# A change to a kernel

A Trainium2 kernel in raw Bass. Each change is traced through the code before it is run; then its result is given, and at the end why.

## The inputs

From the reference program:

~~~python
D_MODEL = 1024
BATCH = 1
SEQ = 256
DEPTH = 2
N_META = 16
HEAD_DIM = 64
N_Q_HEADS = 8
N_KV_HEADS = 2
GROUP = N_Q_HEADS // N_KV_HEADS
ATTN_WIDTH = N_Q_HEADS * HEAD_DIM
KV_WIDTH = N_KV_HEADS * HEAD_DIM
WINDOW = 128
BLOCK = 128
CONV_CH = D_MODEL // 2
CONV_WIDTH = 31
N_BUCKETS = 32
MAX_DISTANCE = 128
D_FF = 2816
N_EXPERTS = 8
TOP_K = 2
D_EXPERT = 1408
N_DENSE = (DEPTH + 1) // 2
N_MOE = DEPTH // 2
ALPHA = (2 * DEPTH) ** 0.25
BETA = (8 * DEPTH) ** -0.25
LN_EPS = 1e-5
Q_END = ATTN_WIDTH
K_END = Q_END + KV_WIDTH
V_END = K_END + KV_WIDTH
GLU_END = V_END + 2 * CONV_CH
GA_END = GLU_END + D_MODEL
GC_END = GA_END + D_MODEL
IN_WIDTH = GC_END
GRID_W = 64
CTX_LEN = 256
N_MIXERS = 2
N_HEADS = 16
HEAD_DIM_2 = D_MODEL // N_HEADS
NA_KH = 8
NA_KW = 16
NA_QCB = NA_KW
NA_KCB = 2 * NA_KW
WA_KV_HEADS = 4
WA_GROUPS = N_HEADS // WA_KV_HEADS
WA_WINDOW = 128
WA_BLOCK = 128
FFN_RES = 0.5
ROPE_BASE = 10000.0
N_MOD = 9
ALPHA_2 = (2 * DEPTH) ** 0.25
NEG_INF = -1e30
def setup_inputs(seed=0):
    out = dict(first_inputs(seed))
    for name, value in second_inputs(seed + 1).items():
        if name != "x":
            out[name + "_2"] = value
    return out
def setup_inputs(seed=0):
    import zlib
    import numpy as np
    out = dict(_drawn_inputs(seed))
    spreads = {}
    factors = {'conv_b': 4.659,
     'conv_ln_g': 14.112,
     'conv_ln_b': 26.286,
     'sinks': 23.664,
     'ctx_2': 121.39,
     'b_mod_2': 7.934,
     'na_rpb_2': 64.0,
     'wa_sinks_2': 143.894,
     'rel_bias': 2.817,
     'c_ctx_2': 3.21}
    for name, (base, spread) in spreads.items():
        noise = np.random.default_rng([zlib.crc32(name.encode()), seed]).standard_normal(out[name].shape)
        drawn = base * np.exp(spread * noise) if base else spread * noise
        out[name] = __import__('jax').numpy.asarray(drawn.astype(out[name].dtype))
    for name, factor in factors.items():
        out[name] = (out[name] * factor).astype(out[name].dtype)
    return out
~~~

## The kernel

This version passes the check below. Parts that the changes do not touch are left out, as marked.

~~~python
import math
from contextlib import ExitStack, nullcontext
import numpy as np
import concourse.bass as bass
import concourse.mybir as mybir
F32 = mybir.dt.float32
F32R = mybir.dt.float32r
U32 = mybir.dt.uint32
ACT = mybir.ActivationFunctionType
ALU = mybir.AluOpType
AX_X = mybir.AxisListType.X
P = 128
D = 1024
KC = D // P
NMETA, SEQ, CTX = 16, 256, 256
L1 = NMETA + SEQ
T2 = SEQ + CTX
# ... lines 18 to 21 left out
HD = 64
SCALE = HD ** -0.5
D_EXP = 1408
KH = D_EXP // P
# ... lines 26 to 29 left out
TAPS = 31
# ... lines 31 to 36 stand in the diff
RAW_SLOTS = 4
# ... lines 38 to 41 left out
U_ROW, U_AT = 320, 48
# ... lines 43 to 49 left out
MOD_STEPS = 2 * 9 * D // 256
MOD_EXPERTS = 6
MOD_PER_EXPERT = MOD_STEPS // MOD_EXPERTS
BW = 400
RPB_R, RPB_C = 15, 31
RPB_LEN = 16 * RPB_R * RPB_C
C_ID, C_PERM, C_COS, C_SIN = 0, 128, 256, 512
C_NAM, C_WAM, C_IOTA, C_END = 768, 832, 1344, 1352
# ... lines 58 to 64 left out
V_BM = V_DW + 2 * KCV * TAPS
# ... lines 66 to 101 left out
    def __init__(self, name, prev, kinds, cols, steps=None):
        self.name, self.prev, self.next, self.kinds, self.cols, self.steps = name, prev, None, kinds, cols, steps
        self.n = len(kinds)
        self.first = self.a0 = self.d0 = 0
        if prev is not None:
            prev.next = self
            self.first, self.a0, self.d0 = prev.first + prev.n, prev.evacs("a"), prev.evacs("d")
        self.p0, self.pieces = self.piece(0, 0), PIECES * self.n
# ... lines 110 to 121 left out
    def evacs(self, kind, s=None):
        d = self.kinds[:s].count("d")
        return self.d0 + d if kind == "d" else self.a0 + len(self.kinds[:s]) - d
# ... lines 125 to 157 left out
    ph = {}
    prev = None
    def add(name, kinds, cols=None, steps=None):
# ... lines 161 to 174 left out
    add_steps("naqkv", "a", linear_steps(eight * 2 + list(range(8, 12)), [LAT] * 8 + [CTXT] * 8 + [BOTH] * 4))
# ... lines 176 to 178 left out
    add_steps("waqkv", "a", linear_steps(list(range(6)) + [4, 5], [LAT] * 6 + [CTXT] * 2))
# ... lines 180 to 184 left out
    def __init__(self, ph, name, half, source, host, first, var, rstd, make):
        self.name, self.half, self.source, self.host, self.first = name, half, ph[source], ph[host], first
        self.q = self.ORDER.index((name, half))
        self.c0 = (LAT, CTXT)[half][0]
        self.t = slice(half * SEQ, half * SEQ + SEQ)
        self.mean, self.centre, self.var, self.rstd, self.make = 0, {0: (0, KC)}, var, rstd, make
        self.squares = {0: (0, 4), 1: (4, KC)}
        self.layer, self.idx = {"b1": (0, 0), "2a0": (0, 3), "2n0": (0, 6), "2b0": (1, 0), "2a1": (1, 3)}[name]
        self.table = ["2a0", "2n0", "2b0", "2a1", "b1"].index(name)
        self.gcol = {"2a0": V_B, "2n0": V_B + 16, "2b0": V_B + 32, "2a1": V_B + 48, "b1": V_LN2 + 16}[name]
    def base(self, c=0):
# ... lines 196 to 208 left out
    last = {n: ph[n].n - KH - KC for n in ("fa0", "fb0", "fa1")}
# ... lines 210 to 215 left out
    def __init__(self, sem):
        self.sem, self.n, self.off = sem, 0, 0
    def inc(self, ins, by=1):
        self.n += by
        ins.then_inc(self.sem, by)
        return ins
    @property
    def value(self):
        return self.n + self.off
def build(nc, ins, out):
    ph = plan()
# ... lines 227 to 232 left out
    ctx = ExitStack()
    with ctx:
        def sb(name, shape, dt=F32, where=None):
            return (where or ctx).enter_context(nc.sbuf_tensor(name, shape, dt))
        def sem(name):
            return ctx.enter_context(nc.semaphore(name))
# ... lines 239 to 245 left out
        UH2, UL2 = [t[:, U_AT:U_AT + KC * T2].rearrange("p (k t) -> p k t", k=KC) for t in (UHF, ULF)]
        TMP = sb("TMP", [P, 4, T2])
# ... lines 248 to 250 left out
        CST = sb("CST", [P, C_END])
        VEC = sb("VEC", [P, V_END])
        MOD = sb("MOD", [P, 2, MOD_STEPS, 2])
# ... lines 254 to 260 left out
        SK2 = sb("SK2", [P, 16])
        NSK1 = sb("NSK1", [P, 2, 8])
        NSK2 = sb("NSK2", [P, 16])
        NM = sb("NM", [P, 8])
        NMX = sb("NMX", [P, 8])
        DEN = sb("DEN", [P, 8])
        ESK = sb("ESK", [P, 8])
        RDEN = sb("RDEN", [P, 8])
# ... lines 269 to 275 left out
        FREE = sb("FREE", [P, 16])
        AB = sb("AB", [P, 5, 2, 2, KC])
# ... lines 278 to 285 left out
        MTILE = [MRAW[:, :], TMP[:, :, :].rearrange("p a b -> p (a b)")]
        SIL, HT = SILHT[:, 0:2, :], SILHT[:, 2:4, :]
# ... lines 288 to 298 stand in the diff
            CONV = sb("CONV", [P, KCV, L1], where=region)
            KZ = sb("KZ", [P, 2, L1], where=region)
# ... lines 301 to 307 left out
            with ExitStack() as sub:
                Q1 = sb("Q1", [P, 5, L1], where=sub)
                B1 = [sb(f"B1_{q}", [P, 8, n], where=sub) for q, n in enumerate((NMETA, NMETA + P, L1))]
# ... lines 311 to 317 stand in the diff
        mod_rows = nc.dram_tensor("mod_rows", (4, 2, MOD_STEPS, 256), F32, kind="Internal").ap()
        na_bias = nc.dram_tensor("na_bias", (8, 2, 64, 2, 2, SEQ), F32, kind="Internal").ap()
        IDENT = CST[:, C_ID:C_ID + P]
# ... lines 321 to 327 left out
        s_pc = sem("s_pc")
# ... lines 329 to 334 left out
        s_eva = sem("s_eva")
        s_evd = sem("s_evd")
        s_ms = sem("s_ms")
        s_uh = sem("s_uh")
        s_ul = sem("s_ul")
# ... lines 340 to 351 left out
        s_dve = sem("s_dve")
        s_sc = sem("s_sc")
        s_sb = sem("s_sb")
        s_ex = sem("s_ex")
        s_tp = sem("s_tp")
        s_pt = sem("s_pt")
        s_pv = sem("s_pv")
        s_o = sem("s_o")
        s_rd = sem("s_rd")
        s_ot = sem("s_ot")
# ... lines 362 to 368 stand in the diff
        s_nb = sem("s_nb")
# ... lines 370 to 387 left out
        s_rsw = sem("s_rsw")
        s_rope = sem("s_rope")
# ... lines 390 to 403 left out
        U_BEFORE = ["win0", "ffn", "win1", "moe", "fa0", "fa0.1", "naqkv", "naqkv.1", "fb0", "fb0.1", "fa1", "fa1.1",
                    "waqkv", "waqkv.1", "fb1"]
        U_IDX = {n: k for k, n in enumerate(U_BEFORE)}
# ... lines 407 to 413 left out
        LN_BASE, base = {}, 0
# ... lines 415 to 420 left out
        SIL_BASE, base = {}, 0
# ... lines 422 to 424 left out
        HID_BASE, base = {}, 0
# ... lines 426 to 430 left out
        atts = {}
        unit = kvn = its = 0
        for name, nq, groups, inner, values in (
                ("b0", 3, 1, 4, 1), ("b1", 2, 1, 4, 1), ("na", 4, 1, 8, 8), ("wa", 2, 2, 4, 2)):
            a = atts[name] = Att()
# ... lines 436 to 442 stand in the diff
                a.layer = int(name[1])
                a.qts = [(0, NMETA), (NMETA, P), (NMETA + P, P)][-nq:]
                a.keys = [(0, NMETA), (0, NMETA + P), (0, L1)][-nq:]
                a.vt = [(0, NMETA), (NMETA, P), (NMETA + P, P)]
            else:
                a.layer = 0 if name == "na" else 1
# ... lines 449 to 464 stand in the diff
            a.hi = a.qts[-1][0] + a.qts[-1][1]
# ... lines 466 to 469 left out
        def slot_piece(p, t):
            x = PIECES * GATES_FROM + t + PIECE_SLOTS - 1
# ... lines 472 to 482 stand in the diff
            own = ([1, 0] if r == 0 else [2]) if len(a.qts) == 3 else [r]
            units = []
            for x, qt in enumerate(own):
                k0, nk = a.keys[qt]
                at = (0, 0) if x == 0 else (SEQ, 3 * P)
# ... lines 488 to 505 stand in the diff
            t = layer * 72 + idx * KC + c
# ... lines 507 to 537 left out
        def _(sp):
# ... lines 539 to 576 left out
            for i in range(DEPTH):
# ... lines 578 to 583 left out
                else:
                    for s, (_, _, k, _) in enumerate(ph["wo0"].steps[:RAW_SLOTS]):
                        load(ph["wo0"], s, ins["w_o"][0][k])
# ... lines 587 to 598 stand in the diff
                            load(ph["wo0"], s, ins["w_o"][0][k])
# ... lines 600 to 602 left out
            sp.wait_ge(s_ln, LN_BASE["2b1"] + KC)
# ... lines 604 to 606 left out
        def _(pool):
# ... lines 608 to 610 left out
            pool.memset(FREE[:, 0:1], 0.0).then_inc(s_mpc, 2)
            pool.memset(FREE[:, 1:2], 0.0).then_inc(s_mev, 2)
# ... lines 613 to 619 stand in the diff
                for qr in range(4):
                    for h in range(16):
                        src = bass.AP(tensor=rpb_rows.tensor,
                                      offset=h * RPB_R * RPB_C + (7 - qr) * RPB_C + 15,
                                      ap=[[RPB_LEN - 1, 64], [RPB_C, 4], [1, 64]])
                        dst = na_bias[h // 2, qr % 2, :, qr // 2, h % 2, :].rearrange("q (r k) -> q r k", r=4)
                        pool.dma_start(dst, src).then_inc(s_nas, 16)
            def bias_row_copies(layer):
                if layer == 0:
                    pool.wait_ge(s_brow, 4)
# ... lines 630 to 640 stand in the diff
                pool.memset(HPAD[:, :, 0:TAPS - 1], 0.0).then_inc(s_ms, 1)
                pool.wait_ge(s_ms, 4 + i)
                for half in range(2):
                    other = 1 - half
                    pool.memset(KZ[other * HD:other * HD + HD, half, :], 0.0).then_inc(s_zero, 1)
# ... lines 646 to 718 left out
            for c in range(KC):
                if c >= 4:
                    pool.wait_ge(s_ul, KC * U_IDX["fa0"] + c - 3)
                pool.tensor_scalar(TMP[:, c % 4, 0:CTX], H[:, c, L1:TALL], mod(0, 1, c, 1), mod(0, 0, c, 1),
                                   ALU.mult, ALU.add).then_inc(s_um, 1)
            for c in range(KC):
                x = H[:, c, L1:TALL]
                pool.tensor_scalar(x, x, ALPHA, None, ALU.mult).then_inc(s_hnew, 1)
            pool.wait_ge(s_ul, KC * (U_IDX["fa0"] + 1))
# ... lines 728 to 763 stand in the diff
            def piece_product(p, s, h, groups, arrives=None):
# ... lines 765 to 769 left out
                for g, x in order:
                    ps, terms, opens, closes = groups[g]
                    if arrives and g == 0:
                        pe.wait_ge(arrives[0], arrives[1][x])
                    col, mh, ml = terms[x]
# ... lines 775 to 849 left out
            def half_sum(hn, j):
# ... lines 851 to 853 left out
                if j == hn.var:
                    pe.wait_ge(s_s2p, (KC - 1) * (hn.q + 1))
                    pe.matmul(PS[7][:, 0:SEQ], ONES[:, :], TMP[:, 1, hn.t], start=True, stop=True).then_inc(s_hv, 1)
            def turned_pairs(r0, r1):
# ... lines 858 to 865 stand in the diff
                seen = []
                for s, (t, e, k, (c0, n)) in enumerate(p.steps):
# ... lines 868 to 917 left out
            def first_attention(i):
                a, p = atts[f"b{i}"], ph[f"win{i}"]
                def values():
                    pe.wait_ge(s_eva, p.evacs("a", GATES_FROM))
                    pe.wait_ge(s_evd, p.evacs("d", GATES_FROM))
                    pe.wait_ge(s_zero, 4 * (i + 1))
                    for j, (c, nt) in enumerate(a.vt):
                        last = pe.transpose(PS[6][0:nt, j * P:(j + 1) * P], Q1[:, 4, c:c + nt], IDENT)
                    last.then_inc(s_vt, 1)
                def scores(t):
                    if t >= 2:
                        pe.wait_ge(s_ex, a.unit0 + t - 1)
                    for _, it, half, qt, nk, _, at, _ in slot_units(a, t):
                        q0, nq = a.qts[qt]
                        last = pe.matmul(PS[4 + t % 2][0:nq, at:at + nk], Q1[:, it, q0:q0 + nq], KZ[:, half, 0:nk],
                                         start=True, stop=True)
                    last.then_inc(s_sc, 1)
# ... lines 935 to 947 left out
                def times_values(t):
# ... lines 949 to 953 left out
                    for y, (_, _, half, qt, _, tiles, _, to) in enumerate(units):
                        q0, nq = a.qts[qt]
                        for x, j in enumerate(tiles):
                            nt = a.vt[j][1]
# ... lines 958 to 962 left out
                def slot(t):
# ... lines 964 to 969 left out
                    if 0 <= t - 3 < SLOTS:
                        times_values(t - 3)
# ... lines 972 to 1040 stand in the diff
            pe.matmul(PS[6][0:8, 0:BW], RB[:, :], OHT[:, 0:BW], start=True, stop=True).then_inc(s_brow, 1)
# ... lines 1042 to 1073 left out
            in_steps("naqkv")
# ... lines 1075 to 1080 left out
            in_steps("waqkv")
# ... lines 1082 to 1090 left out
        def _(act):
# ... lines 1092 to 1243 left out
            def first_attention(i):
                a = atts[f"b{i}"]
                def values():
                    act.wait_ge(s_vt, a.kv0 + 1)
                    for half in range(2):
                        d = slice(half * HD, half * HD + HD)
                        act.activation(VZ[0:NMETA, half, d], PS[6][0:NMETA, d], ACT.Copy)
                        last = act.activation(VZ[:, half, P:3 * P].rearrange("p (j d) -> p j d", d=P)[:, :, d],
                                              PS[6][:, P:3 * P].rearrange("p (j d) -> p j d", d=P)[:, :, d], ACT.Copy)
                    last.then_inc(s_vs, 1)
                def exps(t):
                    act.wait_ge(s_sb, a.unit0 + t + 1)
                    for b, it, half, qt, nk, _, at, _ in slot_units(a, t):
                        nq = a.qts[qt][1]
                        act.activation(SB1[0:nq, t % 4, at:at + nk], PS[4 + t % 2][0:nq, at:at + nk], ACT.Exp,
                                       bias=NM[0:nq, b:b + 1], accum_out=DEN[0:nq, b:b + 1])
                        last = act.activation(ESK[0:nq, b:b + 1], SK1[0:nq, a.layer, 2 * it + half:2 * it + half + 1], ACT.Exp,
                                              bias=NM[0:nq, b:b + 1])
                    last.then_inc(s_ex, 1)
# ... lines 1263 to 1269 left out
                def copy_turned(t):
                    act.wait_ge(s_tp, a.unit0 + t + 1)
                    for _, _, _, qt, _, tiles, _, to in slot_units(a, t):
                        nq = a.qts[qt][1]
                        last = act.activation(PT1[0:NMETA, t % 2, to:to + nq], PS[6][0:NMETA, to:to + nq], ACT.Copy)
                        if len(tiles) > 1:
                            last = act.activation(PT1[:, t % 2, P:len(tiles) * P], PS[6][:, P:len(tiles) * P], ACT.Copy)
                    last.then_inc(s_pt, 1)
                def slot(t):
# ... lines 1279 to 1286 left out
                    if t >= 6 and t % 4 == 2:
                        it = (t - 6) // 4
                        act.wait_ge(s_pv, a.unit0 + 4 * (it + 1))
                        act.activation(AO[:, it, a.lo:a.hi], PS[7][:, a.lo:a.hi], ACT.Copy).then_inc(s_ao, 1)
# ... lines 1291 to 1354 stand in the diff
            act.wait_ge(s_vec, 16)
            norm("emb", H, H, V_EMB, 0, L1, u=plain_u("win0", 0, L1, "emb"))
            act.wait_ge(s_brow, 2)
            act.activation(BROW[:, 0:BW], PS[6][0:8, 0:BW], ACT.Copy).then_inc(s_brow, 1)
# ... lines 1359 to 1388 left out
                def rounded_out(it0, it1):
                    for it in range(it0, it1):
                        act.wait_ge(s_ao, 4 * i + it + 1)
                        act.activation(UH1[:, it, c0:c0 + n], AO[:, it, c0:c0 + n], ACT.Copy).then_inc(s_ath, 1)
# ... lines 1393 to 1433 left out
            in_steps("naqkv", qkv_copies("naqkv"))
# ... lines 1435 to 1438 left out
            in_steps("waqkv", qkv_copies("waqkv"))
# ... lines 1440 to 1447 left out
        def _(dve):
            own = Tally(s_dve)
# ... lines 1450 to 1466 stand in the diff
                dve.wait_ge(s_hi, p.piece(s, h) + 1)
                dve.tensor_tensor(WL[slot][:, 0:hi - lo], RAW[:, p.raw(s), lo:hi],
                                  WH[slot][:, 0:hi - lo].bitcast(F32), ALU.subtract).then_inc(s_lo, 1)
            def ahead(p, s, pieces=range(PIECES)):
                later = p.step_ahead(s)
# ... lines 1472 to 1643 left out
            def first_attention(i):
# ... lines 1645 to 1654 left out
                def biased(t):
                    dve.wait_ge(s_sc, a.unit0 + t + 1)
                    units = slot_units(a, t)
                    for _, it, half, qt, nk, _, at, _ in units:
                        nq = a.qts[qt][1]
                        ps = PS[4 + t % 2][0:nq, at:at + nk]
# ... lines 1661 to 1670 left out
                    last.then_inc(s_sb, 1)
                return normalised, biased
            def rotated(r0, r1):
# ... lines 1674 to 1743 stand in the diff
# ... lines 1744 to 1880 left out
    both = np.stack([g, u], 2).reshape(e, KC, P, 2, KH, P)
# ... lines 1882 to 1956 left out
~~~

## The check

Each version is built for the chip and then run in the instruction-level simulator with its race detector on. The run must end, and the outputs must be finite and agree with the reference within bounds. A version can fail by a data race, a semaphore race, a deadlock, NaN or inf, wrong values, a read of memory that it has not written, or a refusal by the build. The simulator fills memory that was never written with NaN and refuses most reads of bytes that still belong to an earlier tile. The race detector takes semaphore waits and drains, with what follows from them, as order. Queue order serves between TensorE's matmuls and transposes, except in the row-tile case below; on another engine it does not order a compute instruction's write after an earlier compute instruction's read, whatever the distance. It also counts as data races, when nothing orders them, two engines on one PSUM bank and 32-partition quadrant, reads included; two matmuls from different row tiles of one tiling mode into one bank and quadrant; and two Pool instructions in which different Q7 cores both read or both write the same 16 partitions, the cores being counted from each operand's start partition. A wait on an engine's compute instruction covers its earlier compute instructions. Most reads of SBUF or PSUM bytes last written under another tensor's name are refused, padding included.

## Change 1, to the kernel above

~~~diff
--- before.py
+++ after.py
@@ -31,6 +31,7 @@
 GATES_FROM = 7
 ROPE = [8, 9, 0, 1, 2, 3, 4, 5, 6, 7]
 ROPE_STEPS = {5: (0, 2), 6: (2, 4), 7: (4, 6)}
+ROPE_EARLY = 6
 SLOTS = 16
 NBUCK = 32
 NEG = -1e30
@@ -288,11 +289,9 @@
         CBB = [t[:, :].rearrange("p (t e c) -> p t e c", t=2, e=2) for t in (STD, RSTD)]
         with ExitStack() as region:
             QKV = sb("QKV", [P, 24, T2], where=region)
-            NB = sb("NB", [P, 2, 2, SEQ], where=region)
-            QS2 = sb("QS2", [P, 2, T2], where=region)
             SB2 = sb("SB2", [P, 4, T2], where=region)
-            PT2 = sb("PT2", [P, 2, T2], where=region)
-            OS2 = sb("OS2", [P, 4, P], where=region)
+            PT2 = sb("PT2", [P, 4, T2], where=region)
+            OS2 = sb("OS2", [P, 2, 4, P], where=region)
         with ExitStack() as region:
             SG = sb("SG", [P, 16, L1], where=region)
             HPAD = sb("HPAD", [P, KCV, TAPS - 1 + L1], where=region)
@@ -311,7 +310,8 @@
             with ExitStack() as sub:
                 MIXH = sb("MIXH", [P, KC, U_ROW], F32R, sub)
                 MIXL = sb("MIXL", [P, KC, U_ROW], F32R, sub)
-        PS = [ctx.enter_context(nc.psum_tensor(f"PS{b}", [P, 512], F32)) for b in range(8)]
+        PSA = ctx.enter_context(nc.psum_tensor("PS", [P, 8, 512], F32))
+        PS = [PSA[:, b, :] for b in range(8)]
         bias_row = nc.dram_tensor("bias_row", (8, 1, 2 * BW), F32, kind="Internal").ap()
         bias_rows = nc.dram_tensor("bias_rows", (8, P, 2 * BW), F32, kind="Internal").ap()
         rpb_rows = nc.dram_tensor("rpb_rows", (64, RPB_LEN), F32, kind="Internal").ap()
@@ -362,7 +362,6 @@
         s_ath = sem("s_ath")
         s_atl = sem("s_atl")
         s_zero = sem("s_zero")
-        s_stq = sem("s_stq")
         s_vt = sem("s_vt")
         s_vs = sem("s_vs")
         s_nbd = [sem(f"s_nbd{h}") for h in range(2)]
@@ -436,7 +435,7 @@
             a.name, a.groups, a.inner, a.values = name, groups, inner, values
             a.units = 2 * nq
             a.unit0, a.it0, a.kv0 = unit, its, kvn
-            unit += SLOTS if name[0] == "b" else a.units * groups * inner
+            unit += SLOTS if name[0] == "b" else nq * groups * inner
             its += groups * inner
             kvn += values
             if name[0] == "b":
@@ -449,16 +448,11 @@
                 a.qts = [(0, P), (P, P), (2 * P, P), (3 * P, P)][:nq]
                 a.keys = [(0, T2), (0, T2), (SEQ, CTX), (SEQ, CTX)][:nq]
                 a.vt = [(j * P, P) for j in range(4)]
-                a.qs, a.sbf, a.pt, a.os = QS2, SB2, PT2, OS2
                 first_v = 16 if name == "na" else 10
-                a.vsrc = a.vdst = [QKV[:, first_v + v, :] for v in range(values)]
-                if name == "na":
-                    a.keysof = lambda it, grp, c0, n: QKV[:, bass.ds(8 + it, 1), c0:c0 + n].rearrange("p a t -> p (a t)")
-                    a.valuesof = lambda it, grp, nt, col: QKV[0:nt, bass.ds(16 + it, 1), col:col + HD]\
-                        .rearrange("p a t -> p (a t)")
-                else:
-                    a.keysof = lambda it, grp, c0, n: QKV[:, 8 + grp, c0:c0 + n]
-                    a.valuesof = lambda it, grp, nt, col: QKV[0:nt, 10 + grp, col:col + HD]
+                a.vsrc = [QKV[:, first_v + v, :] for v in range(values)]
+                a.chunk = (lambda it: it) if name == "na" else (lambda it: it // 4)
+                a.key0, a.value0 = 8, first_v
+                a.total = nq * groups * inner
                 a.uh, a.ul = UH2, UL2
             a.sink = name != "na"
             a.lo = a.qts[0][0]
@@ -472,11 +466,9 @@
             return (p, *divmod(x, PIECES)) if x < p.pieces else (p.next, *divmod(x - p.pieces, PIECES))
         def multiplied(eng, p, s):
             eng.wait_ge(s_pc, p.piece(s, PIECES - 1) + 1)
-        def unit_of(a, u):
-            half, qt = divmod(u, len(a.qts))
+        def seen_by(a, qt):
             k0, nk = a.keys[qt]
-            tiles = [j for j, (c, n) in enumerate(a.vt) if c >= k0 and c + n <= k0 + nk]
-            return half, qt, k0, nk, tiles
+            return k0, nk, [j for j, (c, n) in enumerate(a.vt) if c >= k0 and c + n <= k0 + nk]
         def slot_units(a, t):
             it, r = divmod(t, 4)
             half, r = divmod(r, 2)
@@ -488,18 +480,14 @@
                 tiles = [j for j, (c, n) in enumerate(a.vt) if c + n <= nk]
                 units.append((2 * (t % 4) + x, it, half, qt, nk, tiles) + at)
             return units
-        def freed(a, it, u, ring):
-            base = a.unit0 + it * a.units
-            if u >= ring:
-                return base + u - ring + 1
-            return base - a.units + max(v for v in range(a.units) if v % ring == u) + 1
-        def later_unit(a, it, u, more):
-            if u < a.units:
-                return it, u
-            return (it + 1, u - a.units) if more else None
-        def reach(eng, sm, value):
-            if not (isinstance(value, int) and value <= 0):
-                eng.wait_ge(sm, value)
+        def value_at(a, v):
+            return len(a.qts) * (v - 2) + 3
+        def out_at(a, it):
+            return len(a.qts) * (it + 1) + 1
+        def turned_bank(r):
+            return PS[1 + 2 * (r % 2)][:, 0:SEQ] if r < ROPE_EARLY else PS[7][:, SEQ:T2]
+        def window_bias_of(it):
+            return TMP[:, 2 * (it % 2):2 * (it % 2) + 2, :]
         def vec(col, n=1):
             return VEC[:, col:col + n]
         def mod(layer, idx, c, s):
@@ -587,12 +575,12 @@
                 if i == 0:
                     a = atts["na"]
                     sp.wait_ge(s_nas, 16 * 64)
-                    sp.wait_ge(s_pc, ph["naqkv"].p0)
-                    with sp.Fori(0, a.inner) as it:
-                        for half in range(2):
-                            sp.wait_ge(s_sb, a.unit0 + it * a.units - a.units + half * len(a.qts) + 2)
-                            sp.dma_start(NB[:, :, half, :], na_bias[it][:, :, :, half, :].rearrange("r q a k -> (r q) a k"))\
-                                .then_inc(s_nbd[half], 16)
+                    sp.wait_ge(s_ul, KC * (U_IDX["naqkv.1"] + 1))
+                    for it in range(a.inner):
+                        if it >= 2:
+                            sp.wait_ge(s_sb, a.unit0 + len(a.qts) * (it - 2) + 2)
+                        sp.dma_start(window_bias_of(it), na_bias[it].rearrange("r q a h k -> (r q) a (h k)"))\
+                            .then_inc(s_nbd[it % 2], 16)
                 if i == 0:
                     for s, (_, _, k, _) in enumerate(ph["wo0"].steps):
                         if s >= RAW_SLOTS:
@@ -613,7 +601,6 @@
             pool.memset(FREE[:, 2:3], 0.0).then_inc(s_mr[0], 16)
             pool.memset(FREE[:, 3:4], 0.0).then_inc(s_mr[1], 16)
             pool.memset(FREE[:, 4:5], 0.0).then_inc(s_ot, 8)
-            pool.memset(FREE[:, 5:6], 0.0).then_inc(s_stq, 16)
             def window_bias():
                 pool.dma_start(rpb_rows, ins["na_rpb"].to_broadcast([64, RPB_LEN])).then_inc(s_rpb, 16)
                 pool.wait_ge(s_rpb, 16)
@@ -630,11 +617,6 @@
                     pool.dma_start(bias_row.rearrange("h a w -> h (a w)"), BROW[:, :]).then_inc(s_browd, 16)
                     pool.wait_ge(s_browd, 16)
                     pool.dma_start(bias_rows, bias_row.to_broadcast([8, P, 2 * BW])).then_inc(s_browd, 16)
-            def stage_queries(a, it, half, src, c0, n):
-                reach(pool, s_sc, a.unit0 + it * a.units - (0 if half else a.units // 2))
-                r = slice(HD * half, HD * half + HD)
-                pool.tensor_copy(a.qs[r, half, 0:n], src[r, bass.ds(it, 1), c0:c0 + n]
-                                 .rearrange("p a t -> p (a t)")).then_inc(s_stq, 1)
             for i in range(DEPTH):
                 if i == 1:
                     pool.wait_ge(s_pc, ph["win1"].p0)
@@ -728,36 +710,13 @@
             two_halves("b1")
             two_halves("2a0")
             a = atts["na"]
-            pool.wait_ge(s_evd, ph["naqkv"].d0)
-            pool.wait_ge(s_stq, 2 * a.it0)
-            pool.memset(QS2[:, :, :], 0.0).then_inc(s_zero, 1)
-            pool.wait_ge(s_eva, ph["naqkv"].evacs("a"))
-            pool.wait_ge(s_zero, 9)
-            with pool.Fori(0, a.inner) as it:
-                for half in range(2):
-                    pool.wait_ge(s_nbd[half], (it + 1) * 16)
-                    pool.wait_ge(s_stq, 2 * (a.it0 + it) + half)
-                    mask = CST[:, C_NAM:C_NAM + 64].rearrange("p (a k) -> p a k", a=1).to_broadcast([P, 4, 64])
-                    for qt in range(2):
-                        nbv = NB[:, qt, half, :].rearrange("p (r k) -> p r k", r=4)
-                        last = pool.tensor_tensor(nbv, nbv, mask, ALU.add)
-                    last.then_inc(s_nb, 1)
-                    pool.wait_ge(s_nb, 2 * it + half + 1)
-                    stage_queries(a, it, half, QKV, 0, T2)
-            pool.wait_ge(s_stq, 2 * atts["wa"].it0)
+            mask = CST[:, C_NAM:C_NAM + 64].rearrange("p (a k) -> p a k", a=1).to_broadcast([P, 16, 64])
+            for it in range(a.inner):
+                pool.wait_ge(s_nbd[it % 2], 16 * (it // 2 + 1))
+                nbv = window_bias_of(it).rearrange("p a (r k) -> p (a r) k", k=64)
+                pool.tensor_tensor(nbv, nbv, mask, ALU.add).then_inc(s_nb, 1)
             for name in ("2n0", "2b0", "2a1"):
                 two_halves(name)
-            a = atts["wa"]
-            pool.wait_ge(s_evd, ph["waqkv"].d0)
-            pool.wait_ge(s_stq, 2 * a.it0)
-            pool.memset(QS2[:, :, :], 0.0).then_inc(s_zero, 1)
-            pool.wait_ge(s_zero, 10)
-            for grp in range(a.groups):
-                pool.wait_ge(s_rope, (6, 10)[grp])
-                with pool.Fori(0, a.inner) as i:
-                    for half in range(2):
-                        stage_queries(a, i + grp * a.inner, half, QKV, 0, SEQ)
-            pool.wait_ge(s_stq, 2 * (a.it0 + a.groups * a.inner))
             modulate("fb1", "2n1", 1, 6, SEQ)
         @block.tensor
         def _(pe):
@@ -858,8 +817,8 @@
                 for r in range(r0, r1):
                     pe.wait_ge(s_eva, ph["waqkv"].evacs("a", ROPE[r] // 2 + 1))
                     if r >= 2:
-                        pe.wait_ge(s_rope, r - 1)
-                    pe.matmul(PS[1 + 2 * (r % 2)][:, 0:SEQ], CST[:, C_PERM:C_PERM + P], QKV[:, ROPE[r], 0:SEQ],
+                        pe.wait_ge(s_rope, r - 1 if r < ROPE_EARLY else r)
+                    pe.matmul(turned_bank(r), CST[:, C_PERM:C_PERM + P], QKV[:, ROPE[r], 0:SEQ],
                               start=True, stop=True).then_inc(s_rsw, 1)
             def in_steps(name):
                 p = ph[name]
@@ -972,69 +931,80 @@
                 return slot
             def attention(name):
                 a = atts[name]
-                def values():
-                    for v, src in enumerate(a.vsrc):
-                        if v >= 2:
-                            pe.wait_ge(s_vs, a.kv0 + v - 1)
-                        for j, (c, nt) in enumerate(a.vt):
-                            last = pe.transpose(PS[3 + v % 2][0:nt, j * P:(j + 1) * P], src[:, c:c + nt], IDENT)
-                        last.then_inc(s_vt, 1)
-                def scores(it, u, grp):
-                    half, qt, k0, nk, _ = unit_of(a, u)
-                    q0, nq = a.qts[qt]
-                    if qt == 0:
-                        pe.wait_ge(s_stq, 2 * (a.it0 + it) + half + 1)
-                    reach(pe, s_ex, freed(a, it, u, 3))
-                    pe.matmul(PS[u % 3][0:nq, 0:nk], a.qs[:, half, q0:q0 + nq], a.keysof(it, grp, k0, nk),
-                              start=True, stop=True).then_inc(s_sc, 1)
-                def turn(it, u):
-                    half, qt, k0, nk, tiles = unit_of(a, u)
-                    nq = a.qts[qt][1]
-                    pe.wait_ge(s_ex, a.unit0 + it * a.units + u + 1)
-                    reach(pe, s_pt, freed(a, it, u, 2))
-                    for x, j in enumerate(tiles):
-                        c, nt = a.vt[j]
-                        last = pe.transpose(PS[3 + u % 2][0:nt, x * P:x * P + nq],
-                                            a.sbf[0:nq, u % 4, c - k0:c - k0 + nt], IDENT[0:nq, 0:nq])
+                n = len(a.qts)
+                def value(v):
+                    if v < 2:
+                        bank = PS[4 + v]
+                    else:
+                        bank = PS[7]
+                        pe.wait_ge(s_atl, a.it0 + v - 2)
+                    for j, (c, nt) in enumerate(a.vt):
+                        last = pe.transpose(bank[:, j * P:(j + 1) * P], a.vsrc[v][:, c:c + nt], IDENT)
+                    last.then_inc(s_vt, 1)
+                def scores(g):
+                    it, qt = divmod(g, n)
+                    k0, nk, _ = seen_by(a, qt)
+                    if g >= 2:
+                        pe.wait_ge(s_ex, a.unit0 + g - 1)
+                    if name == "wa" and qt == 0 and it >= 4:
+                        pe.wait_ge(s_rope, ROPE_EARLY + it - 3)
+                    for half in range(2):
+                        r = slice(HD * half, HD * half + HD)
+                        last = pe.matmul(PS[2 * (g % 2) + half][:, 0:nk], QKV[r, it, qt * P:(qt + 1) * P],
+                                         QKV[r, a.key0 + a.chunk(it), k0:k0 + nk], start=True, stop=True)
+                    last.then_inc(s_sc, 1)
+                def turn(g):
+                    k0, nk, tiles = seen_by(a, g % n)
+                    pe.wait_ge(s_ex, a.unit0 + g + 1)
+                    if g:
+                        pe.wait_ge(s_pt, a.unit0 + g)
+                    else:
+                        pe.wait_ge(s_vs, a.kv0 + 2)
+                    for half in range(2):
+                        for x, j in enumerate(tiles):
+                            c = a.vt[j][0] - k0
+                            last = pe.transpose(PS[4 + half][:, x * P:(x + 1) * P], SB2[:, 2 * (g % 2) + half, c:c + P], IDENT)
                     last.then_inc(s_tp, 1)
-                def times_values(it, u, grp):
-                    half, qt, k0, nk, tiles = unit_of(a, u)
-                    nq = a.qts[qt][1]
-                    reach(pe, s_o, freed(a, it, u, 2))
-                    pe.wait_ge(s_pt, a.unit0 + it * a.units + u + 1)
-                    for x, j in enumerate(tiles):
-                        nt = a.vt[j][1]
-                        last = pe.matmul(PS[5 + u % 2][0:nq, 0:HD], a.pt[0:nt, u % 2, x * P:x * P + nq],
-                                         a.valuesof(it, grp, nt, j * P + HD * half),
-                                         start=(x == 0), stop=(x == len(tiles) - 1))
+                def times_values(g):
+                    it, qt = divmod(g, n)
+                    _, _, tiles = seen_by(a, qt)
+                    pe.wait_ge(s_pt, a.unit0 + g + 1)
+                    pe.wait_ge(s_vs, a.kv0 + a.chunk(it) + 1)
+                    if g:
+                        pe.wait_ge(s_o, a.unit0 + g)
+                    for half in range(2):
+                        out = PS[6][:, HD * half:HD * half + HD]
+                        for x, j in enumerate(tiles):
+                            last = pe.matmul(out, PT2[:, 2 * (g % 2) + half, x * P:(x + 1) * P],
+                                             QKV[:, a.value0 + a.chunk(it), j * P + HD * half:j * P + HD * half + HD],
+                                             start=(x == 0), stop=(x == len(tiles) - 1))
                     last.then_inc(s_pv, 1)
-                def pair(i, grp, more):
-                    it = i + grp * a.inner
-                    for u in range(a.units):
-                        if u:
-                            turn(it, u)
-                        later = later_unit(a, it, u + 3, more)
-                        if later:
-                            scores(*later, grp)
-                        times_values(it, u, grp)
-                    if more:
-                        turn(it + 1, 0)
-                    pe.wait_ge(s_o, a.unit0 + it * a.units + a.units)
-                    reach(pe, s_atl, a.it0 + it)
-                    for q, (q0, nq) in enumerate(a.qts):
-                        last = pe.transpose(PS[7][:, q0:q0 + nq], a.os[0:nq, q, :], IDENT[0:nq, 0:nq])
+                def out_turned(it):
+                    pe.wait_ge(s_o, a.unit0 + n * (it + 1))
+                    pe.wait_ge(s_atl, a.it0 + it)
+                    pe.wait_ge(s_vs, a.kv0 + min(it + 3, a.values))
+                    for qt in range(n):
+                        last = pe.transpose(PS[7][:, qt * P:(qt + 1) * P], OS2[:, it % 2, qt, :], IDENT)
                     last.then_inc(s_ot, 1)
-                values()
-                pe.wait_ge(s_vs, a.kv0 + a.values)
-                for grp in range(a.groups):
-                    if grp:
-                        turned_pairs(6, 10)
-                    for u in range(3):
-                        scores(grp * a.inner, u, grp)
-                    turn(grp * a.inner, 0)
-                    with pe.Fori(0, a.inner - 1) as i:
-                        pair(i, grp, True)
-                    pair(a.inner - 1, grp, False)
+                scores(0)
+                value(0)
+                value(1)
+                scores(1)
+                for g in range(a.total + 2):
+                    if g + 2 < a.total:
+                        scores(g + 2)
+                    if g < a.total:
+                        turn(g)
+                    if 1 <= g <= a.total:
+                        times_values(g - 1)
+                    if name == "wa" and ROPE_EARLY + g < len(ROPE):
+                        turned_pairs(ROPE_EARLY + g, ROPE_EARLY + g + 1)
+                    for v in range(2, a.values):
+                        if g == value_at(a, v):
+                            value(v)
+                    for it in range(a.total // n):
+                        if g == out_at(a, it):
+                            out_turned(it)
             pe.wait_ge(s_ms, 3)
             norm("emb", H, ONES, 0, L1, s_x, lambda c: 16)
             pe.wait_ge(s_btab, 16 * 3)
@@ -1291,64 +1261,47 @@
                 return slot
             def attention(name):
                 a = atts[name]
-                def exps(it, u):
-                    half, qt, k0, nk, _ = unit_of(a, u)
-                    nq = a.qts[qt][1]
-                    b = u % 4
-                    reach(act, s_o, freed(a, it, u, 4))
-                    act.wait_ge(s_sb, a.unit0 + it * a.units + u + 1)
-                    last = act.activation(a.sbf[0:nq, b, 0:nk], PS[u % 3][0:nq, 0:nk], ACT.Exp, bias=NM[0:nq, b:b + 1],
-                                          accum_out=DEN[0:nq, b:b + 1])
+                n = len(a.qts)
+                def exps(g):
+                    it, qt = divmod(g, n)
+                    _, nk, _ = seen_by(a, qt)
+                    act.wait_ge(s_sb, a.unit0 + g + 1)
+                    for half in range(2):
+                        b = 2 * (g % 2) + half
+                        last = act.activation(SB2[:, b, 0:nk], PS[b][:, 0:nk], ACT.Exp, bias=NM[:, b:b + 1],
+                                              accum_out=DEN[:, b:b + 1])
                     if a.sink:
-                        c = 2 * it + half
-                        col = SK2[:, bass.ds(c, 1)]
-                        last = act.activation(ESK[0:nq, b:b + 1], col[0:nq, :], ACT.Exp, bias=NM[0:nq, b:b + 1])
+                        b = 2 * (g % 2)
+                        last = act.activation(ESK[:, b:b + 2], ESK[:, b:b + 2], ACT.Exp)
                     last.then_inc(s_ex, 1)
-                def copy_turned(it, u):
-                    half, qt, k0, nk, tiles = unit_of(a, u)
-                    nq = a.qts[qt][1]
-                    reach(act, s_pv, freed(a, it, u, 2))
-                    act.wait_ge(s_tp, a.unit0 + it * a.units + u + 1)
-                    if nq == P and all(a.vt[j][1] == P for j in tiles):
-                        act.activation(a.pt[:, u % 2, 0:len(tiles) * P], PS[3 + u % 2][:, 0:len(tiles) * P],
-                                       ACT.Copy).then_inc(s_pt, 1)
-                    else:
-                        for x, j in enumerate(tiles):
-                            nt = a.vt[j][1]
-                            last = act.activation(a.pt[0:nt, u % 2, x * P:x * P + nq],
-                                                  PS[3 + u % 2][0:nt, x * P:x * P + nq], ACT.Copy)
-                        last.then_inc(s_pt, 1)
-                def values():
-                    for v, dst in enumerate(a.vdst):
-                        act.wait_ge(s_vt, a.kv0 + v + 1)
-                        if all(nt == P for _, nt in a.vt):
-                            last = act.activation(dst, PS[3 + v % 2][:, :], ACT.Copy)
-                        else:
-                            for j, (c, nt) in enumerate(a.vt):
-                                last = act.activation(dst[0:nt, j * P:(j + 1) * P], PS[3 + v % 2][0:nt, j * P:(j + 1) * P],
-                                                      ACT.Copy)
-                        last.then_inc(s_vs, 1)
-                def pair(i, grp, more):
-                    it = i + grp * a.inner
-                    for u in range(a.units):
-                        if u:
-                            copy_turned(it, u)
-                        later = later_unit(a, it, u + 2, more)
-                        if later:
-                            exps(*later)
-                    if more:
-                        copy_turned(it + 1, 0)
+                def copy_turned(g):
+                    _, nk, _ = seen_by(a, g % n)
+                    act.wait_ge(s_tp, a.unit0 + g + 1)
+                    if g >= 2:
+                        act.wait_ge(s_pv, a.unit0 + g - 1)
+                    for half in range(2):
+                        last = act.activation(PT2[:, 2 * (g % 2) + half, 0:nk], PS[4 + half][:, 0:nk], ACT.Copy)
+                    last.then_inc(s_pt, 1)
+                def value(v):
+                    act.wait_ge(s_vt, a.kv0 + v + 1)
+                    act.activation(a.vsrc[v], PS[4 + v if v < 2 else 7], ACT.Copy).then_inc(s_vs, 1)
+                def rounded_out(it):
                     act.wait_ge(s_ot, a.it0 + it + 1)
-                    act.activation(a.uh[:, bass.ds(it, 1), a.lo:a.hi].rearrange("p a t -> p (a t)"),
-                                   PS[7][:, a.lo:a.hi], ACT.Copy).then_inc(s_ath, 1)
-                values()
-                for grp in range(a.groups):
-                    for u in range(2):
-                        exps(grp * a.inner, u)
-                    copy_turned(grp * a.inner, 0)
-                    with act.Fori(0, a.inner - 1) as i:
-                        pair(i, grp, True)
-                    pair(a.inner - 1, grp, False)
+                    act.activation(UH2[:, it, 0:n * P], PS[7][:, 0:n * P], ACT.Copy).then_inc(s_ath, 1)
+                value(0)
+                value(1)
+                exps(0)
+                for g in range(a.total + 3):
+                    if 1 <= g <= a.total:
+                        copy_turned(g - 1)
+                    if g + 1 < a.total:
+                        exps(g + 1)
+                    for v in range(2, a.values):
+                        if g == value_at(a, v) + 1:
+                            value(v)
+                    for it in range(a.total // n):
+                        if g == out_at(a, it) + 1:
+                            rounded_out(it)
             for s in range(AHEAD):
                 for h in range(PIECES):
                     high(ph["win0"], s, h)
@@ -1450,17 +1403,6 @@
             def link(ins):
                 own.inc(ins)
                 dve.wait_ge(s_dve, own.value)
-            class looped:
-                def __init__(self, i, n_iter, per):
-                    self.i, self.n_iter, self.per = i, n_iter, per
-                def __enter__(self):
-                    self.n0 = own.n
-                    own.off = 0 if isinstance(self.i, int) else self.i * self.per
-                def __exit__(self, *a):
-                    assert own.n - self.n0 == self.per, (own.n - self.n0, self.per)
-                    own.off = 0
-                    if not isinstance(self.i, int):
-                        own.n = self.n0 + self.per * self.n_iter
             def low(p, s, h):
                 lo, hi = bounds(p, s, h)
                 slot = p.piece_slot(s, h)
@@ -1674,70 +1616,72 @@
                 for r in range(r0, r1):
                     dve.wait_ge(s_rsw, r + 1)
                     x, t = QKV[:, ROPE[r], 0:SEQ], TMP[:, r % 2, 0:SEQ]
-                    own.inc(dve.tensor_tensor(t, PS[1 + 2 * (r % 2)][:, 0:SEQ], CST[:, C_SIN:C_SIN + SEQ], ALU.mult))
+                    own.inc(dve.tensor_tensor(t, turned_bank(r), CST[:, C_SIN:C_SIN + SEQ], ALU.mult))
                     link(dve.tensor_tensor(x, x, CST[:, C_COS:C_COS + SEQ], ALU.mult))
                     dve.tensor_tensor(x, x, t, ALU.add).then_inc(s_rope, 1)
             def attention(name):
                 a = atts[name]
-                def has_bias(u):
-                    return unit_of(a, u)[3] == T2
-                def biased(it, u):
-                    half, qt, k0, nk, _ = unit_of(a, u)
-                    q0, nq = a.qts[qt]
-                    b = u % 4
-                    reach(dve, s_ex, freed(a, it, u, 4))
-                    dve.wait_ge(s_sc, a.unit0 + it * a.units + u + 1)
-                    ps = PS[u % 3]
-                    if has_bias(u):
-                        n = SEQ
+                n = len(a.qts)
+                inverse = {}
+                def biased(g):
+                    it, qt = divmod(g, n)
+                    _, nk, _ = seen_by(a, qt)
+                    b = 2 * (g % 2)
+                    dve.wait_ge(s_sc, a.unit0 + g + 1)
+                    both = PSA[:, b:b + 2, 0:nk]
+                    if nk == T2:
                         if name == "na":
-                            bias = NB[:, qt, half, :]
+                            bias = window_bias_of(it)[:, qt, :].rearrange("p (h k) -> p h k", h=2)
                             if qt == 0:
-                                dve.wait_ge(s_nb, 2 * it + half + 1)
+                                dve.wait_ge(s_nb, it + 1)
                         else:
-                            bias = CST[:, C_WAM + SEQ * qt:C_WAM + SEQ * (qt + 1)]
-                        link(dve.tensor_tensor(ps[0:nq, 0:n], ps[0:nq, 0:n], bias, ALU.add))
+                            bias = CST[:, C_WAM + SEQ * qt:C_WAM + SEQ * (qt + 1)].rearrange("p (h k) -> p h k", h=1)\
+                                .to_broadcast([P, 2, SEQ])
+                        near = PSA[:, b:b + 2, 0:SEQ]
+                        link(dve.tensor_tensor(near, near, bias, ALU.add))
                     if a.sink:
-                        link(dve.tensor_reduce(NMX[0:nq, b:b + 1], ps[0:nq, 0:nk], AX_X, ALU.max, negate=True))
-                        nsk = NSK2[:, bass.ds(2 * it + half, 1)]
-                        dve.tensor_tensor(NM[0:nq, b:b + 1], NMX[0:nq, b:b + 1], nsk[0:nq, :], ALU.min).then_inc(s_sb, 1)
+                        link(dve.tensor_reduce(NMX[:, b:b + 2], both, AX_X, ALU.max, negate=True))
+                        link(dve.tensor_tensor(NM[:, b:b + 2], NMX[:, b:b + 2], NSK2[:, 2 * it:2 * it + 2], ALU.min))
+                        dve.tensor_tensor(ESK[:, b:b + 2], NM[:, b:b + 2], SK2[:, 2 * it:2 * it + 2], ALU.add).then_inc(s_sb, 1)
                     else:
-                        dve.tensor_reduce(NM[0:nq, b:b + 1], ps[0:nq, 0:nk], AX_X, ALU.max,
-                                          negate=True).then_inc(s_sb, 1)
-                def scaled(it, u):
-                    half, qt, k0, nk, _ = unit_of(a, u)
-                    nq = a.qts[qt][1]
-                    b = u % 4
+                        dve.tensor_reduce(NM[:, b:b + 2], both, AX_X, ALU.max, negate=True).then_inc(s_sb, 1)
+                def inverted(g):
+                    b = 2 * (g % 2)
+                    dve.wait_ge(s_ex, a.unit0 + g + 1)
                     if a.sink:
-                        link(dve.tensor_tensor(DEN[0:nq, b:b + 1], DEN[0:nq, b:b + 1], ESK[0:nq, b:b + 1], ALU.add))
-                    link(dve.reciprocal(RDEN[0:nq, b:b + 1], DEN[0:nq, b:b + 1]))
-                    dve.wait_ge(s_pv, a.unit0 + it * a.units + u + 1)
-                    dve.tensor_scalar(a.os[0:nq, qt, HD * half:HD * half + HD], PS[5 + u % 2][0:nq, 0:HD],
-                                      RDEN[0:nq, b:b + 1], None, ALU.mult).then_inc(s_o, 1)
-                def pair(i, grp, more):
-                    it = i + grp * a.inner
-                    reach(dve, s_ot, a.it0 + it)
-                    for u in range(a.units):
-                        later = later_unit(a, it, u + 3, more)
-                        if later:
-                            biased(*later)
-                        dve.wait_ge(s_ex, a.unit0 + it * a.units + u + 1)
-                        scaled(it, u)
+                        link(dve.tensor_tensor(DEN[:, b:b + 2], DEN[:, b:b + 2], ESK[:, b:b + 2], ALU.add))
+                    if g >= 2:
+                        dve.wait_ge(s_o, a.unit0 + g - 1)
+                    own.inc(dve.reciprocal(RDEN[:, b:b + 2], DEN[:, b:b + 2]))
+                    inverse[g] = own.value
+                def scaled(g):
+                    it, qt = divmod(g, n)
+                    b = 2 * (g % 2)
+                    dve.wait_ge(s_dve, inverse[g])
+                    dve.wait_ge(s_pv, a.unit0 + g + 1)
+                    if qt == 0 and it >= 2:
+                        dve.wait_ge(s_ot, a.it0 + it - 1)
+                    dve.tensor_tensor(OS2[:, it % 2, qt, :].rearrange("p (h d) -> p h d", h=2),
+                                      PS[6][:, 0:P].rearrange("p (h d) -> p h d", h=2),
+                                      RDEN[:, b:b + 2].rearrange("p (h d) -> p h d", d=1).to_broadcast([P, 2, HD]),
+                                      ALU.mult).then_inc(s_o, 1)
+                def rest_out(it):
                     dve.wait_ge(s_ath, a.it0 + it + 1)
-                    uu = slice(a.lo, a.hi)
-                    dve.tensor_tensor(a.ul[:, bass.ds(it, 1), uu].rearrange("p a t -> p (a t)"),
-                                      PS[7][:, a.lo:a.hi],
-                                      a.uh[:, bass.ds(it, 1), uu].rearrange("p a t -> p (a t)").bitcast(F32),
+                    dve.tensor_tensor(UL2[:, it, 0:n * P], PS[7][:, 0:n * P], UH2[:, it, 0:n * P].bitcast(F32),
                                       ALU.subtract).then_inc(s_atl, 1)
-                per = sum(has_bias(u) + 1 + 2 * a.sink for u in range(a.units))
-                for grp in range(a.groups):
-                    if grp:
-                        rotated(6, 10)
-                    for u in range(3):
-                        biased(grp * a.inner, u)
-                    with dve.Fori(0, a.inner - 1) as i, looped(i, a.inner - 1, per):
-                        pair(i, grp, True)
-                    pair(a.inner - 1, grp, False)
+                biased(0)
+                for g in range(a.total + 3):
+                    if g + 1 < a.total:
+                        biased(g + 1)
+                    if g < a.total:
+                        inverted(g)
+                    if 1 <= g <= a.total:
+                        scaled(g - 1)
+                    if name == "wa" and ROPE_EARLY + g < len(ROPE):
+                        rotated(ROPE_EARLY + g, ROPE_EARLY + g + 1)
+                    for it in range(a.total // n):
+                        if g == out_at(a, it) + 1:
+                            rest_out(it)
             def conv(layer, c0, n, lo, hi):
                 for w in range(lo, hi):
                     for c in range(KCV):
~~~

### Trace

1. The hunks in order.
- `ROPE_EARLY = 6` is added.
- `NB` and `QS2` go; `PT2` becomes [P,4,T2], `OS2` [P,2,4,P].
- The eight PSUM tensors become one `PSA`; `PS[b]` are views.
- `s_stq` and its preset go.
- A unit now holds both halves: `nq * groups * inner` units; `chunk`, `key0`, `value0`, `total` are new.
- New helpers: `seen_by`, `value_at`, `out_at`, `turned_bank` (banks 1, 3, then `PS[7][:, SEQ:T2]`), `window_bias_of` (in `TMP`).
- SP loads the bias into `TMP`; `s_ul`, `s_sb`, `s_nbd`.
- Pool loses `stage_queries` with its `s_rope`, `s_eva`, `s_evd`, `s_zero` waits and keeps the mask add.
- `turned_pairs` uses `turned_bank`; new `s_rope` value.
- PE, ACT and DVE `attention` are unrolled: scores in banks 0-3, turns in 4-5, products in 6, output, late values and late rope in 7.
- `looped` goes; `rotated` reads `turned_bank`.

2. Bases. na: `unit0` 32, `it0` 8, `kv0` 2, n 4, total 32. wa: `unit0` 64, `it0` 16, `kv0` 10, n 2, total 16. `it0` 8 matches the `s_ot` preset of 8. Space per partition: -4096 -4096 +4096 +2048 bytes, a net fall.

3. Operands. The two score matmuls use row tiles 0:64 and 64:128 and go to `PS[2 * (g % 2) + half]`, different banks. In `times_values` both halves go to bank 6 with 128 rows; half 0's group stops before half 1's `start`, so only bits of a finished group are cleared. DVE reads `PSA[:, b:b + 2, 0:nk]`; the Trainium skill, "Advanced Engine Details and Errata", states that trn2 can read several banks in one instruction. Each DVE instruction has one PSUM input, and Pool touches only SBUF.

4. Bias in `TMP`. Source `r q a h k -> (r q) a (h k)` is [128,2,512], as is the slot; `a` is `qr // 2`, the query tile. The Pool view has 2 x 8 = 16 rows of 64, matching the broadcast. Does load it=2 overwrite slot 0 early? It waits `s_sb >= 34`, raised by `biased(1)`, the last reader of pair 0's bias. That follows Pool's `s_nbd[0] >= 16` wait through `s_nb`, so one DMA per semaphore is in flight. For it=7 the wait is 54, `biased(21)`. The earlier users of `TMP` before the `s_ul` wait are in lines left out.

5. na, rings of two. `scores(2)` rewrites banks 0-1 after `s_ex >= 33`, `exps(0)`. `biased(2)` rewrites `NM[:, 0:2]` after `s_sc >= 35`, which follows the same wait. `exps(2)` rewrites `SB2[:, 0:2]` after `copy_turned(0)` waited `s_tp >= 33`, and `DEN[:, 0:2]` after `s_sb >= 35`, a DVE instruction later than `inverted(0)`. `turn(0)` waits `s_vs >= 4` for banks 4-5; `turn(1)` waits `s_pt >= 33`. `copy_turned(2)` waits `s_pv >= 33`. `inverted(2)` and `times_values(1)` both wait `s_o >= 33`. `scaled(8)` reuses `OS2[:, 0]` after `s_ot >= 9`. Every reuse has its wait.

6. na, bank 7. PE: `value(2)` at g=3, `out_turned(0)` at g=5, `value(3)` at g=7, `out_turned(1)` at g=9. `out_turned(0)` waits `s_vs >= 5`, ACT's copy of value 2 at its g=4. `value(3)` waits `s_atl >= 9`, `rest_out(0)` at DVE g=6, which waited `s_ath >= 9`, so ACT and DVE read in turn. Is there a cycle? DVE g=6 needs `scores(7)` (PE g=5), `exps(6)` (ACT g=5), `times_values(5)` (PE g=6) and `rounded_out(0)` (ACT g=6); none needs PE g=7. Last trip: `value(7)` at g=23 precedes `times_values(28)`; `out_at(7)` = 33 lies in `range(34)`, and 34 in `range(35)`. The na schedule runs through.

7. Removed waits. Pool's `s_eva` wait and `s_rope >= 6` reached PE through `s_stq`. The new `scores(0)` reads `QKV` and writes bank 1 with no printed wait for either, and `scores` waits on `s_rope` only for `it >= 4`. The lines between `in_steps` and `attention` are left out, so this point stays open.

8. wa, late rope among itself. `turned_pairs` for r=6..9 runs at PE g=0..3 into one region. r=7 waits `s_rope >= 7`, the end of `rotated(6)`; r=9 waits 9. `scores(8)`, pair 4, waits `s_rope >= 7`, and `ROPE[6]` is 4; pair 7 waits 10, and `ROPE[9]` is 7. Those counts agree.

9. wa, late rope against the output in bank 7. `out_at(a, 0)` = 2 x 1 + 1 = 3. PE g=3 issues `scores(5)`, `turn(3)`, `times_values(2)`, then `turned_pairs(9, 10)`, which writes `PS[7][:, 256:512]` and raises `s_rsw` to 10, then `out_turned(0)`, which writes `PS[7][:, 0:256]` on 128 partitions. DVE g=3 issues `biased(4)`, `inverted(3)`, `scaled(2)`, then `rotated(9, 10)`: `wait_ge(s_rsw, 10)` and `tensor_tensor(t, turned_bank(r), ...)` reading `PS[7][:, 256:512]`.
Does PE wait for that read? `out_turned(0)` waits `s_o >= 66` (`scaled(1)`, DVE g=2), `s_atl >= 16` (met in na) and `s_vs >= 12` (`value(1)`). The latest DVE event that PE has seen is `s_rope >= 9`, the end of `rotated(8)`. None covers `rotated(9)`.
Does DVE wait for the transposes? Its waits up to there are `s_sc >= 69`, `s_ex >= 68`, `s_o >= 66`, `s_pv >= 67`, `s_rsw >= 10` and its own `s_dve`; all come from instructions issued before `out_turned(0)`. `s_ot` is first waited in `scaled(4)`, at g=5.
The columns are disjoint, but the Trainium skill, "PSUM — Partial Sum Buffer", states that another address in the same bank and quadrant still collides, and the check counts it as a race. A TensorE write and a VectorE read of bank 7 are unordered.

10. The same bank once more. ACT's `rounded_out(0)` at g=4 waits `s_ot >= 17` and reads `PS[7][:, 0:256]`. Before it `exps(5)` waits `s_sb >= 70`, `biased(5)` at DVE g=4, later than `rotated(9)`, so this pair is ordered. `out_turned(1)` at g=5 waits `s_atl >= 17`, `rest_out(0)`.

11. Weighing. No refusal and no cycle follows from the printed lines, and na closes wherever the lines are printed. The open points of steps 4 and 7 would also be data races, if they are faults at all. The conflict of step 9 lacks an ordering on every schedule and is met at g=3 of the wa attention. The forecast is a data race on bank 7 between `out_turned(0)` and `rotated(9, 10)`.

Verdict before the run: it fails with a data race (chance of passing: 4 in 100).

### Result

The version failed with a data race.

~~~text
PsumBankConflict: PSUM bank conflict (core 0): DVE READ(PS) and the earlier PE WRITE(PS) both use PSUM bank 7, partitions 0-31, and nothing orders them: the earlier instruction is PE instruction #23162 and engine DVE is only synchronized with PE instructions through #23160.
Prior Instruction I-27598 :  PE Matmult out=[dt.float32@PS_set+3712:[[4096, 128], [1, 128]]] in=[dt.float32@CST_set:[[1352, 128], [1, 128]], dt.float32@OS2_set+128:[[1024, 128], [1, 128]]] start_tensor_calc=True stop_tensor_calc=True is_transpose=True tile_size=(128, 128) tile_position=(0, 0)  update:S[s_ot]++1
Current Instruction I-41973 : DVE TensorTensor wait:S[s_rsw]>=10 out=[dt.float32@TMP_set+512:[[2048, 128], [1, 256]]] in=[dt.float32@PS_set+3840:[[4096, 128], [1, 256]], dt.float32@CST_set+512:[[1352, 128], [1, 256]]] op=AluOpType.mult  update:S[s_dve]++1
~~~

## Trying a fix

Step 9 found it: PE #23162, offset 3712 = 7*512+128, is the second transpose of `out_turned(0)`; the DVE read at 3840 = 7*512+256, after `s_rsw >= 10`, is `rotated(9, 10)`. PE must wait for that rotation before the transposes.

~~~diff
--- before.py
+++ after.py
@@ -984,4 +984,6 @@
                     pe.wait_ge(s_atl, a.it0 + it)
                     pe.wait_ge(s_vs, a.kv0 + min(it + 3, a.values))
+                    if name == "wa":
+                        pe.wait_ge(s_rope, len(ROPE))
                     for qt in range(n):
                         last = pe.transpose(PS[7][:, qt * P:(qt + 1) * P], OS2[:, it % 2, qt, :], IDENT)
~~~

`s_rope >= 10` follows the last late read of bank 7. No cycle: `rotated(9, 10)` needs `scores(4)`, `exps(3)`, `times_values(2)` and the product raising `s_rsw` to 10, all issued before `out_turned(0)` or free of it. `rounded_out(0)` follows through `s_ot`. No space changes. The remaining risk is a fault hidden behind this stop, in later wa trips or left-out lines after them; the printed wa rings close, so passing is likely. Chance of passing: 84 in 100.

The patched version passed the check.

The pass confirms that the wait closes the bank 7 race and that no second fault followed in this check; the patched version was not run on a chip. The patch is a cure: it orders the read before the transposes. PE also waits there for the two instructions of `rotated(9, 10)` that follow the read. The later pairs need no such wait, so the wait under a guard on `it == 0` would order the same pair.

## Why change 1 failed

The Trainium skill, "PSUM — Partial Sum Buffer", gives the deciding rule: two engines on one bank and quadrant collide, disjoint columns included. On a chip an overlap would raise `PSUM_COLLISION` and likely corrupt the read (not run). Before the change the rope products stayed in banks 1 and 3, away from the output's bank 7, so `rotated` and the output transposes did not meet.

The trace in hindsight. Step 9 decided it, naming the pair that the run reported. Steps 4 and 7 rested on left-out lines: the earlier users of `TMP`, and the waits before `scores(0)`. The patched version differs only by the wait in `out_turned`, which comes after those accesses, so the checker finds no race at either. Step 3's two-bank PSUM operands were also accepted by the build.

To carry over. When a change moves a product into spare columns of a PSUM bank that another stage uses, find the trip where both fall together and check that waits order every two accesses of different engines to one quadrant of that bank, reads included; disjoint columns do not separate them.
